# A change to a kernel

A Trainium2 kernel in raw Bass. Each change is traced through the code before it is run; then its result is given, and at the end why.

## The inputs

From the reference program:

~~~python
D_MODEL = 1024
BATCH = 1
SEQ = 256
DEPTH = 2
N_A_LAYERS = DEPTH // 2
N_B_LAYERS = DEPTH - N_A_LAYERS
RMS_EPS = 1e-6
RWKV_HEAD = 64
RWKV_HEADS = D_MODEL // RWKV_HEAD
LORA_DECAY = 64
LORA_AAA = 64
LORA_MV = 32
LORA_GATE = 160
LNX_EPS = 64e-5
ATT_HEAD = 64
HEADS_PER_GROUP = D_MODEL // ATT_HEAD
DILATED_GROUPS = ((128, 1), (512, 4), (2048, 16))
N_GROUPS = len(DILATED_GROUPS)
BLOCK = 128
ROPE_THETA = 10000.0
Q_WIDTH = N_GROUPS * HEADS_PER_GROUP * ATT_HEAD
O_WIDTH = HEADS_PER_GROUP * ATT_HEAD
D_FF = -(-8 * D_MODEL // (3 * 256)) * 256
kernel_name = "yoco_rwkv7_dilated_window_hybrid"
_drawn_inputs = setup_inputs
def setup_inputs(seed: int = 0) -> dict:
    key = jax.random.key(seed)
    ks = iter(jax.random.split(key, 64))
    D, NA, NB = D_MODEL, N_A_LAYERS, N_B_LAYERS
    nrm = lambda shape, scale: jax.random.normal(next(ks), shape, jnp.float32) * scale
    gain = lambda shape: 1.0 + nrm(shape, 0.02)
    return {
        "x": nrm((BATCH, SEQ, D), 1.0),
        "a_norm_g": gain((NA, D)),
        "a_mu": jax.random.uniform(next(ks), (NA, 6, D), jnp.float32),
        "a_w_r": nrm((NA, D, D), D ** -0.5),
        "a_w_k": nrm((NA, D, D), D ** -0.5),
        "a_w_v": nrm((NA, D, D), D ** -0.5),
        "a_w0": jax.random.uniform(next(ks), (NA, D), jnp.float32, -6.5, -1.5),
        "a_w1": nrm((NA, D, LORA_DECAY), D ** -0.5),
        "a_w2": nrm((NA, LORA_DECAY, D), 0.1 * LORA_DECAY ** -0.5),
        "a_a0": nrm((NA, D), 0.1),
        "a_a1": nrm((NA, D, LORA_AAA), D ** -0.5),
        "a_a2": nrm((NA, LORA_AAA, D), 0.5 * LORA_AAA ** -0.5),
        "a_v0": nrm((NA - 1, D), 0.1),
        "a_v1": nrm((NA - 1, D, LORA_MV), D ** -0.5),
        "a_v2": nrm((NA - 1, LORA_MV, D), 0.5 * LORA_MV ** -0.5),
        "a_g1": nrm((NA, D, LORA_GATE), D ** -0.5),
        "a_g2": nrm((NA, LORA_GATE, D), LORA_GATE ** -0.5),
        "a_k_k": 0.85 + nrm((NA, D), 0.05),
        "a_k_a": 1.0 + nrm((NA, D), 0.05),
        "a_r_k": -0.04 + nrm((NA, RWKV_HEADS, RWKV_HEAD), 0.02),
        "a_lnx_g": gain((NA, D)),
        "a_lnx_b": nrm((NA, D), 0.01),
        "a_w_o": nrm((NA, D, D), D ** -0.5),
        "kv_norm_g": gain((D,)),
        "w_kv": nrm((D, 2 * Q_WIDTH), D ** -0.5),
        "k_norm_g": gain((N_GROUPS, ATT_HEAD)),
        "b_norm_g": gain((NB, D)),
        "b_w_q": nrm((NB, D, Q_WIDTH), D ** -0.5),
        "b_q_norm_g": gain((NB, N_GROUPS, ATT_HEAD)),
        "b_w_o": nrm((NB, O_WIDTH, D), O_WIDTH ** -0.5),
        "f_norm_g": gain((DEPTH, D)),
        "f_w_gu": nrm((DEPTH, D, 2 * D_FF), D ** -0.5),
        "f_w_down": nrm((DEPTH, D_FF, D), D_FF ** -0.5),
    }
def setup_inputs(seed=0):
    import zlib
    import numpy as np
    out = dict(_drawn_inputs(seed))
    spreads = {}
    factors = {'a_w1': 8.0,
     'a_w2': 8.0,
     'a_lnx_g': 5.291,
     'a_lnx_b': 8.0,
     'kv_norm_g': 8.0,
     'k_norm_g': 8.0,
     'b_norm_g': 8.0,
     'b_q_norm_g': 8.0,
     'f_norm_g': 2.877}
    for name, (base, spread) in spreads.items():
        noise = np.random.default_rng([zlib.crc32(name.encode()), seed]).standard_normal(out[name].shape)
        drawn = base * np.exp(spread * noise) if base else spread * noise
        out[name] = __import__('jax').numpy.asarray(drawn.astype(out[name].dtype))
    for name, factor in factors.items():
        out[name] = (out[name] * factor).astype(out[name].dtype)
    return out
~~~

## The kernel

This version passes the check below. Parts that the changes do not touch are left out, as marked.

~~~python
import math
import numpy as np
import concourse.bass as bass
from concourse import mybir
from contextlib import ExitStack
F32 = mybir.dt.float32
I32 = mybir.dt.int32
F32R = mybir.dt.float32r
ALU = mybir.AluOpType
ACT = mybir.ActivationFunctionType
AX = mybir.AxisListType
P = 128
D, T = 1024, 256
KT, RT = D // P, T // P
HD = 64
LW, LG = 64, 160
FF = -(-8 * D // (3 * 256)) * 256
NF = FF // P
GROUPS = ((128, 1), (512, 4), (2048, 16))
NG = len(GROUPS)
KAPPA = math.exp(-0.5)
RMS_EPS, LNX_EPS = 1e-6, 64e-5
# ... lines 23 to 29 stand in the diff
    f = np.arange(P)[None, :]
    out = {"ident": (p == f).astype(np.float32)}
    out["halves"] = (p // HD == f // HD).astype(np.float32)
    strict, incl = (p < f), (p <= f)
# ... lines 34 to 64 left out
def program(nc, ins, out):
    ctx = ExitStack()
    with ctx:
        def sb(name, shape, dt=F32):
            return ctx.enter_context(nc.sbuf_tensor(name, shape, dt))
        def sem(name):
            return ctx.enter_context(nc.semaphore(name))
# ... lines 72 to 76 left out
        par = sb("par", [P, KT, NR])
# ... lines 78 to 80 left out
        small = sb("small", [P, 64])
        ring = sb("ring", [P, 6144])
        wmix = sb("wmix", [P, 4, KT * 256])
        WORK = 28000
# ... lines 85 to 91 left out
        work = first.enter_context(nc.sbuf_tensor("work", [P, WORK], F32))
# ... lines 93 to 95 left out
        ident, halves = C("ident"), C("halves")
# ... lines 97 to 104 left out
        bank = [ctx.enter_context(nc.psum_tensor(f"bank{i}", [P, 512], F32)) for i in range(3)]
# ... lines 106 to 108 left out
        bank = [b[:, :] for b in bank]
        names = {}
        def S(name):
            if name not in names:
                names[name] = sem(name)
            return names[name]
        cv = Carve()
        hT = cv.take(KT * T, "p (k t) -> p k t", k=KT)
# ... lines 117 to 119 left out
        tw = cv.take(T)
        ta = cv.take(T)
        tg = cv.take(2 * T, "p (k t) -> p k t", k=2)
        gat = cv.at
        xs = [cv.take(KT * T, "p (k t) -> p k t", k=KT) for _ in range(3)]
        hn = cv.take(RT * D, "p (r d) -> p r d", r=RT)
        w1s = cv.take(KT * LW, "p (k n) -> p k n", k=KT)
        a1s = cv.take(KT * LW, "p (k n) -> p k n", k=KT)
        g1s = cv.take(KT * LG, "p (k n) -> p k n", k=KT)
        cg = Carve(gat)
        Us = cg.take(8 * P, "p (u t) -> p u t", u=8)
# ... lines 131 to 173 left out
        def sb2(name, shape, dt=F32):
            return second.enter_context(nc.sbuf_tensor(name, shape, dt))
# ... lines 176 to 178 left out
        fhn = sb2("fhn", [P, RT, D])
# ... lines 180 to 202 left out
        ahn, ahn2 = (once[:, w * RT * D:(w + 1) * RT * D].rearrange("p (r d) -> p r d", r=RT) for w in range(2))
# ... lines 204 to 209 left out
        UNITS, RAWS = 6, 3
        wpj = ctx.enter_context(nc.sbuf_tensor("wpj", [P, 2, 2, HALF], F32R))
        rawh = [ring[:, i * HALF:(i + 1) * HALF] for i in range(RAWS)]
# ... lines 213 to 218 stand in the diff
        s_l2 = S("lora2_loaded")
        s_gu = [S(f"gate_up{i}_loaded") for i in range(2)]
        s_dn = [S(f"down{i}_loaded") for i in range(2)]
# ... lines 222 to 225 left out
        def _(sp):
            for r in range(RT):
                sp.dma_start(x[:, r, :], ins["x"][0][r * P:(r + 1) * P, :]).then_inc(s_x[r], 16)
# ... lines 229 to 238 stand in the diff
                for i, free in ((1, "pe_k"), (0, "pe_r"), (2, "pe_v")):
                    if it is not None:
                        sp.wait_ge(S(free), it)
                    c0 = 0 if it is None else it * 256
                    sp.dma_start(wmix[:, i, :].rearrange("p (k n) -> p k n", k=KT),
                                 cols[i][:, :, bass.ds(c0, 256)]).then_inc(s_wm[i], 16)
                    if it is None and i == 1:
                        sp.dma_start(cst[:, P:NCONST], ins["const"][:, P:NCONST]).then_inc(s_const, 16)
                if it is not None:
                    sp.wait_ge(S("pe_z"), it * 2)
                    sp.wait_ge(S("pe_g"), it)
                c0 = 0 if it is None else it * 256
                sp.dma_start(w2s[:, :], ins["a_w2"][0][:, bass.ds(c0, 256)]).then_inc(s_l2, 16)
                sp.dma_start(a2s[:, :], ins["a_a2"][0][:, bass.ds(c0, 256)]).then_inc(s_l2, 16)
                sp.dma_start(g2s[:, 0, :], ins["a_g2"][0][0:P, bass.ds(c0, 256)]).then_inc(s_l2, 16)
                sp.dma_start(g2s[0:LG - P, 1, :], ins["a_g2"][0][P:LG, bass.ds(c0, 256)]).then_inc(s_l2, 16)
                if it is not None:
                    sp.wait_ge(S("pe_wo"), it * 4)
                sp.dma_start(wmix[:, 3, :].rearrange("p (n d) -> p n d", n=2),
                             wo_rows[0 if it is None else it]).then_inc(s_wm[3], 16)
            load_mix(None)
            load_gain(1, ins["f_norm_g"][0])
            for it in range(1, NGRP):
                load_mix(it)
            def load_ffn(layer, f, b, n, first):
                gu = ins["f_w_gu"][layer].rearrange("(k p) (m n) -> p m k n", p=P, m=2)
                if not first:
                    sp.wait_ge(S("dve_gu_lo"), n)
                for m in range(2):
                    sp.dma_start(raw[b][:, 0:2048].rearrange("p (k m n) -> p k m n", k=KT, m=2)[:, :, m, :],
                                 gu[:, m, :, bass.ds(f * P, P)]).then_inc(s_gu[b], 16)
                if not first:
                    sp.wait_ge(S("dve_dn_lo"), n)
                sp.dma_start(raw[b][:, 2048:3072], ins["f_w_down"][layer][bass.ds(f * P, P), :]).then_inc(s_dn[b], 16)
            def ffn(layer):
                base = layer * NF
                for b in range(2):
                    load_ffn(layer, b, b, None, True)
                with sp.Fori(1, NF // 2) as i:
                    for b in range(2):
                        done = i * 2 + (base + b - 1)
                        load_ffn(layer, i * 2 + b, b, done, False)
            ffn(0)
            sp.wait_ge(S("dve_hn"), 2 * RT)
            load_gain(0, ins["kv_norm_g"])
            load_gain(1, ins["b_norm_g"][0])
            kvw = ins["w_kv"].rearrange("(k p) (m g n) -> p m k g n", p=P, m=2, g=NG)
            qw = ins["b_w_q"][0].rearrange("(k p) (g n) -> p k g n", p=P, g=NG)
            srcs = [kvw[:, 0], qw, kvw[:, 1]]
            def load_half(p, u, fresh):
                if not fresh:
                    sp.wait_ge(S("dve_w_lo"), p * UNITS + (u + 1 - RAWS))
                c0 = p * P
                k0 = u % 2 * (KT // 2)
                for g in range(NG):
                    sp.dma_start(rawh[u % RAWS].rearrange("p (k g n) -> p k g n", g=NG, n=P)[:, :, g, :],
                                 srcs[u // 2][:, k0:k0 + KT // 2, g, bass.ds(c0, P)]).then_inc(s_raw[u % RAWS], 16)
            sp.wait_ge(S("dve_gu_lo"), NF)
            sp.wait_ge(S("dve_dn_lo"), NF)
            for u in range(RAWS):
                load_half(0, u, True)
            sp.wait_ge(S("dve_ffn"), 4)
            for w, n in ((0, "k_norm_g"), (1, "b_q_norm_g")):
                src = ins[n] if w == 0 else ins[n][0]
                sp.dma_start(qkg[:, w], src.partition_broadcast(P)).then_inc(s_qkg, 16)
            for u in range(RAWS, UNITS):
                load_half(0, u, False)
            sp.dma_start(wo_v, ins["b_w_o"][0].rearrange("(k p) d -> p k d", p=P)).then_inc(s_wo, 16)
# ... lines 307 to 309 left out
            sp.wait_ge(S("dve_ahn"), 2 * RT)
            load_gain(0, ins["f_norm_g"][1])
            sp.wait_ge(S("dve_w_lo"), KT * UNITS)
            ffn(1)
            for r in range(RT):
                sp.wait_ge(S("dve_ffn"), 4 + 2 * (r + 1))
                sp.dma_start(out[0][r * P:(r + 1) * P, :], x[:, r, :]).then_inc(s_out, 16)
            sp.wait_ge(s_out, 16 * RT)
        @block.tensor
        def _(pe):
            def mm(o, a, b, start=True, stop=True):
                return pe.matmul(o, a, b, start=start, stop=stop)
            def turn_rows(src, n0):
                for r in range(RT):
                    pe.wait_ge(S(src[1]), n0 + r + 1)
                    for j in range(2):
                        for q in range(4):
                            k = 4 * j + q
                            m = pe.transpose(bank[2 * r + j][:, q * P:(q + 1) * P], src[0][:, r, k * P:(k + 1) * P], ident)
                        m.then_inc(S("pe_turned"), 1)
            pe.wait_ge(s_ident, 16)
            pe.wait_ge(s_rows, 16)
# ... lines 332 to 356 stand in the diff
                    for k in range(k0, k0 + KT // 2):
                        w = wmix[:, i, :].rearrange("p (k n) -> p k n", k=KT)[:, k, n * P:(n + 1) * P]
                        m = mm(bank[b][:, n * T:(n + 1) * T], w, src[:, k, :], k == 0, k == KT - 1)
                if 3 in quarters:
                    m.then_inc(S(name), 1)
            def turn_output(it, chunks=range(2), b=2):
                pe.wait_ge(S("dve_on"), it * 2 + (chunks[-1] - 1))
                for n in range(2):
                    for c in chunks:
                        m = pe.transpose(bank[b][:, (2 * n + c) * P:(2 * n + c + 1) * P], on[:, c, n, :], ident)
                m.then_inc(S("pe_on"), 1)
            def product_o(it, tiles=range(RT), done=0):
                pe.wait_ge(S("dve_y"), it + done)
                if tiles[0] == 0:
                    pe.wait_ge(s_wm[3], it * 16)
                for r in tiles:
                    for j in range(2):
                        for n in range(2):
                            w = wmix[:, 3, :].rearrange("p (n d) -> p n d", n=2)[:, n, j * 512:(j + 1) * 512]
                            m = mm(bank[WO_BANKS[2 * r + j]], yT[:, n, r * P:(r + 1) * P], w, n == 0, n == 1)
                        m.then_inc(S("pe_wo"), 1)
            def group(it, behind=True, ahead=True):
# ... lines 379 to 395 left out
                mm(bank[3], halves, sq.rearrange("p n t -> p (n t)")).then_inc(S("pe_ss"), 1)
# ... lines 397 to 410 left out
                mm(bank[7], halves, rkr.rearrange("p n t -> p (n t)")).then_inc(S("pe_bonus"), 1)
# ... lines 412 to 512 left out
                for n in range(2):
                    mm(bank[6][:, n * P:(n + 1) * P], ar[:, n, 1, 1, :], St[:, n, :], True, False)
                    for h in range(2):
# ... lines 516 to 518 left out
                        mm(o, M[:, 4 + u, 3, :], Vn[:, 1, n, hh], False, False)
                        m = mm(o, M[:, 4 + u, 1, :], UUs[:, 1, n, hh], False, h == 1)
                m.then_inc(S("pe_o"), 1)
            pe.wait_ge(s_wm[1], 16)
            pe.wait_ge(S("dve_mix"), 1)
            project(7, 1, xk, "pe_k")
            pe.wait_ge(S("act_lora"), 4)
            pe.wait_ge(S("dve_mix"), 3)
            pe.wait_ge(s_const, 16)
            group(0, behind=False)
            for it in range(1, NGRP):
                group(it, ahead=it < NGRP - 1)
            turn_output(NGRP, [0])
            product_o(NGRP, [0])
            turn_output(NGRP, [1], 3)
            product_o(NGRP, [1], 1)
            def ffn(layer):
                base = layer * NF
                turn_rows((fhn, "dve_hn"), RT * (1 + layer))
                pe.wait_ge(S("dve_hsp"), 4 * (layer + 1))
                def gate_up(f, b, b_free=True):
                    pe.wait_ge(S("dve_gu_lo"), f + (base + 1))
                    if b_free:
                        pe.wait_ge(S("dve_act"), f + (base - 1))
                    for m_ in range(2):
                        o = bank[4 + b][:, m_ * T:(m_ + 1) * T]
                        for k in range(KT):
                            for n, (sw, sh) in enumerate(PASSES):
                                m = mm(o, gus[b][:, sw, k, m_, :], hparts[:, sh, k, :],
                                       k == 0 and n == 0, k == KT - 1 and n == 2)
                    m.then_inc(S("pe_gu"), 1)
                def down(f, b, first=False, last=False):
                    pe.wait_ge(S("dve_act"), f + (base + 1))
                    pe.wait_ge(S("dve_dn_lo"), f + (base + 1))
                    for r in range(RT):
                        for j in range(2):
                            for n, (sa_, sw) in enumerate(PASSES):
                                m = mm(bank[2 * r + j], asp[:, b, sa_, r * P:(r + 1) * P],
# ... lines 557 to 578 left out
            for r in range(RT):
                pe.wait_ge(S("dve_ahn"), RT + r + 1)
                for j in range(2):
# ... lines 582 to 584 left out
                    m.then_inc(S("pe_turned"), 1)
# ... lines 586 to 672 left out
            for r in range(RT):
                for j in range(2):
                    for k in range(KT):
                        m = mm(bank[2 * r + j], oT[:, k, r * P:(r + 1) * P], wo_v[:, k, j * 512:(j + 1) * 512], k == 0, k == KT - 1)
# ... lines 677 to 679 left out
        def _(act):
            def A(o, i, f, **k):
                return act.activation(o, i, f, **k)
            def squares(n, scratch, rows_ready=None, count=0):
                for r in range(RT):
                    if n == 0:
                        act.wait_ge(s_x[r], 16)
                    if rows_ready:
                        act.wait_ge(S(rows_ready), count + 2 * (r + 1))
                    if n or r:
# ... lines 690 to 707 stand in the diff
            def square_output(it, c):
                act.wait_ge(S("dve_oc"), it * 2 + (c - 1))
                A(osq[:, c * T:(c + 1) * T], oc[:, c * T:(c + 1) * T], ACT.Square).then_inc(S("act_osq"), 1)
            def group(it, behind=True):
                if behind:
# ... lines 713 to 715 left out
                for n in range(2):
                    m = A(sz[:, n, :], bank[0][:, n * T:(n + 1) * T], ACT.Sigmoid, bias=pgc(n, "w0"))
                m.then_inc(S("act_sz"), 1)
                act.wait_ge(S("pe_z"), it * 2 + 2)
                for n in range(2):
                    m = A(sa[:, n, :], bank[1][:, n * T:(n + 1) * T], ACT.Sigmoid, bias=pgc(n, "a0"))
                m.then_inc(S("act_sa"), 1)
                act.wait_ge(S("pe_k"), it + 1)
                if behind:
                    act.wait_ge(S("dve_on"), it * 2)
                for n in range(2):
                    A(kkr[:, n, :], bank[7][:, n * T:(n + 1) * T], ACT.Copy, scale=pgc(n, "k_k"))
# ... lines 728 to 730 left out
                A(E1[:, :, :], Gc[:, :, :], ACT.Exp, scale=-KAPPA).then_inc(S("act_E"), 1)
                A(En.rearrange("p (q t) -> p q t", q=4), Gc[:, :, 1:129], ACT.Exp, scale=KAPPA).then_inc(S("act_E"), 1)
                A(gsm[:, 2:4], gsm[:, 0:2], ACT.Exp, scale=-KAPPA).then_inc(S("act_E"), 1)
# ... lines 734 to 738 left out
                A(gT, bank[5], ACT.Copy).then_inc(S("act_g"), 1)
                act.wait_ge(S("pe_tk"), it + 1)
                A(kPn.rearrange("p n i -> p (n i)"), bank[1][:, 0:256], ACT.Copy)
                A(bPn.rearrange("p n i -> p (n i)"), bank[1][:, 256:512], ACT.Copy).then_inc(S("act_kn"), 1)
                act.wait_ge(S("pe_v"), it + 1)
                A(vT, bank[6], ACT.Copy).then_inc(S("act_v"), 1)
                act.wait_ge(S("pe_tv"), it + 1)
                A(Vn.rearrange("p c n i -> p (c n i)"), bank[6], ACT.Copy).then_inc(S("act_vn"), 1)
                act.wait_ge(S("pe_z0"), it + 1)
                A(Zs, bank[6][:, 0:256], ACT.Copy).then_inc(S("act_z"), 1)
                lo, up = BLK
                for q in range(2):
                    act.wait_ge(S("pe_T"), it * 2 + q + 1)
                    A(Tc[lo, 4 * q:4 * q + 4, :], bank[4 + q][lo, 0:256].rearrange("p (u t) -> p u t", u=4), ACT.Copy).then_inc(S("act_T"), 1)
                for q in range(2):
                    act.wait_ge(S("pe_U"), it * 12 + 11 + q)
                    A(Us[lo, 4 * q:4 * q + 4, up], bank[2 + q][lo, 0:256].rearrange("p (u t) -> p u t", u=4), ACT.Copy).then_inc(S("act_U"), 1)
                for c in range(2):
                    if c == 1:
                        act.wait_ge(S("pe_z1"), it + 1)
                        A(Zs, bank[4][:, 0:256], ACT.Copy).then_inc(S("act_z"), 1)
                    act.wait_ge(S("pe_uu"), it * 2 + c + 1)
                    A(UUs[:, c, :, :].rearrange("p n i -> p (n i)"), bank[(1, 5)[c]][:, 0:256], ACT.Copy).then_inc(S("act_uu"), 1)
# ... lines 762 to 766 left out
            def ffn(layer):
                base = layer * NF
                def gu_hi(f, b, n):
                    act.wait_ge(s_gu[b], n * 32)
                    A(wsp[:, b, 0, 0:2048], raw[b][:, 0:2048], ACT.Copy).then_inc(S("act_gu_hi"), 1)
                def dn_hi(f, b, n, used=True):
                    act.wait_ge(s_dn[b], n * 16)
                    if used:
                        act.wait_ge(S("pe_dn"), f + (layer * (NF - 1) - 1))
                    A(wsp[:, b, 0, 2048:3072], raw[b][:, 2048:3072], ACT.Copy).then_inc(S("act_dn_hi"), 1)
# ... lines 777 to 779 left out
                n0 = layer * (NF // 2)
# ... lines 781 to 784 left out
                for r in range(RT):
                    for j in range(2):
                        act.wait_ge(S("pe_turned"), (4, 16)[layer] + 2 * r + j + 1)
                        A(hparts[:, 0, 4 * j:4 * j + 4, r * P:(r + 1) * P],
                          bank[2 * r + j].rearrange("p (q t) -> p q t", q=4), ACT.Copy).then_inc(S("act_hsp"), 1)
# ... lines 790 to 803 left out
            def rows_hi(parts, b0, n0):
                for i in range(4):
                    act.wait_ge(S("pe_turned"), n0 + i + 1)
                    r, j = i // 2, i % 2
                    A(parts[:, 0, 4 * j:4 * j + 4, r * P:(r + 1) * P],
                      bank[b0 + i].rearrange("p (q t) -> p q t", q=4), ACT.Copy).then_inc(S("act_aturned"), 1)
            def half_hi(p, u, used=True):
# ... lines 811 to 813 left out
                A(wpj[:, u % 2, 0, :], rawh[u % RAWS], ACT.Copy).then_inc(S("act_w_hi"), 1)
# ... lines 815 to 819 left out
            def heads(p, b, follow=True):
                def copy_raw(w, r):
                    act.wait_ge(S("pe_half"), p * (2 * UNITS) + (4 * w + r + 3))
                    A(akr[:, 2 * w + r, :], bank[r][:, 0:384], ACT.Copy).then_inc(S("act_raw"), 1)
# ... lines 824 to 842 left out
                def copy_qk(w, dst):
                    for r in range(RT):
                        act.wait_ge(S("pe_qkT"), p * 4 + (2 * w + r + 1))
                        A(dst[:, :, r * P:(r + 1) * P], bank[5 + r][:, 0:384].rearrange("p (g t) -> p g t", g=3),
                          ACT.Copy).then_inc(S("act_qkT"), 1)
                def copy_v(r):
                    act.wait_ge(S("pe_half"), p * (2 * UNITS) + (r + 11))
                    A(Vs[:, r, :], bank[r][:, 0:384], ACT.Copy).then_inc(S("act_Vs"), 1)
                def scale_out():
                    act.wait_ge(S("pe_o2"), b + 1)
                    act.wait_ge(S("dve_rden"), b + 1)
                    for i in range(4):
                        h, r = i // 2, i % 2
                        A(ao[:, r, h * HD:(h + 1) * HD], bank[7][:, i * HD:(i + 1) * HD], ACT.Copy,
                          scale=asm[:, 12 + i:13 + i]).then_inc(S("act_ao"), 1)
# ... lines 858 to 875 left out
                if B:
                    act.wait_ge(S("pe_oT"), b + 1)
                    dst = oT[:, bass.ds(b, 1), :].rearrange("p k t -> p (k t)")
                    A(dst, bank[7][:, 256:512], ACT.Copy).then_inc(S("act_oT"), 1)
# ... lines 880 to 886 left out
        def _(dve):
# ... lines 888 to 892 left out
            class Seq:
# ... lines 894 to 899 left out
                def mark(self, m):
                    m.then_inc(chain, 1)
                    if self.it is None:
                        self.n += 1
                    else:
                        self.k += 1
# ... lines 906 to 915 left out
            def step(m):
                q.mark(m)
                q.sync()
            step(dve.memset(onec[:, :], 1.0))
            dve.memset(mhalf[:, :], -0.5).then_inc(S("dve_mhalf"), 1)
            def scale_rows(o, gi, count, r, name):
                dve.wait_ge(s_gain[gi], count)
                stt(o[:, r, :], x[:, r, :], small[:, 4 + r:5 + r], gain[:, gi, :], ALU.mult, ALU.mult).then_inc(S(name), 1)
            def norm(n, o, name, gi, count):
                for r in range(RT):
                    dve.wait_ge(S("act_ss"), n * RT + r + 1)
# ... lines 927 to 942 stand in the diff
                dve.tensor_scalar(dT[:, ks, 0:1], hT[:, ks, 0:1], -1.0, None, ALU.mult)
                step(tt(dT[:, ks, 1:T], hT[:, ks, 0:T - 1], hT[:, ks, 1:T], ALU.subtract))
            def mix(i, dst, name, k0=0, n=KT):
                for k in range(k0, k0 + n):
# ... lines 947 to 964 stand in the diff
            step(dve.tensor_copy(trib[:, :, :], tri_f))
            def pgc(n, name):
                i = ROWS.index(name)
# ... lines 968 to 972 left out
            def norm_output(it, c):
# ... lines 974 to 977 left out
                step(dve.tensor_reduce(st[1], o, AX.X, ALU.add))
                step(dve.tensor_scalar(st[2], st[1], 1.0 / HD, None, ALU.mult))
# ... lines 980 to 983 left out
                step(dve.tensor_reduce(st[3], osq[:, cut].rearrange("p (u i) -> p u i", u=4), AX.X, ALU.add))
                dve.tensor_scalar(st[4], st[3], 1.0 / HD, LNX_EPS, ALU.mult, ALU.add).then_inc(S("dve_var"), 1)
                dve.wait_ge(S("pool_ors"), it * 2 + (c - 1))
                tt(on[:, c, :, :].rearrange("p n (h i) -> p (n h) i", h=2), occ, wide_[1], ALU.mult).then_inc(S("dve_on"), 1)
            def gate_output(it, c=None):
# ... lines 989 to 996 left out
                tt(y, y, ga, ALU.mult).then_inc(S("dve_y"), 1)
            def add_output(it, quarters=range(4)):
                for i in quarters:
                    dve.wait_ge(S("pe_wo"), it * 4 + (i - 3))
                    xv_ = x[:, i // 2, (i % 2) * 512:(i % 2 + 1) * 512]
                    tt(xv_, bank[WO_BANKS[i]], xv_, ALU.add).then_inc(S("dve_xadd"), 1)
            def group(it, behind=True):
# ... lines 1004 to 1006 left out
                dve.tensor_copy(pg[:, :, NR:NR + 1].rearrange("p n o -> p (n o)"), omk[:, two]).then_inc(S("dve_pg"), 1)
# ... lines 1008 to 1018 left out
                tt(gsm[:, 0:2], g0[:, :, 0, 128], g1[:, :, 1, 64], ALU.add).then_inc(S("dve_G"), 1)
                dve.wait_ge(S("act_sa"), it + 1)
                for n in range(2):
                    m = dve.tensor_scalar(t1[:, n, :], sa[:, n, :], pgc(n, "k_a"), pg[:, n, NR:NR + 1], ALU.mult, ALU.add)
# ... lines 1023 to 1031 left out
                q.mark(dve.tensor_copy(pl[:, :, :], par[:, two, lg:lg + 2]))
                dve.wait_ge(S("pe_r"), it + 1)
                for n in range(2):
                    m = stt(rkr[:, n, :], bank[4][:, n * T:(n + 1) * T], pgc(n, "r_k"), kT_[:, n, :], ALU.mult, ALU.mult)
                m.then_inc(S("dve_rkr"), 1)
                arf = ar.rearrange("p n c m t -> p (n c) m t")
                tt(arf[:, :, 1, :], v4(bank[4]), E1[:, :, 1:129], ALU.mult)
# ... lines 1039 to 1041 left out
                step(dve.reciprocal(rn, nrm))
                step(tt(kn, flat(kkr), rn, ALU.mult))
                q.mark(tt(bb, kn, flat(sa), ALU.mult))
                stt(arf[:, :, 0, :], v4(kn), -1.0, E1[:, :, 0:128], ALU.mult, ALU.mult)
                q.sync()
                tt(flat(bP), bb, En, ALU.mult).then_inc(S("dve_scaled"), 1)
                if behind:
                    add_output(it)
                eye2 = C("eye2").rearrange("p (o t) -> p o t", o=1).broadcast_to([P, 4, HD])
# ... lines 1051 to 1056 stand in the diff
                    dve.copy_predicated(M[:, u, :, :], trib[:, :, :], bank[2 + u % 4].rearrange("p (m t) -> p m t", m=4)).then_inc(S("dve_mats"), 1)
                    if u % 4 == 3:
                        h = u // 4
                        dve.wait_ge(S("dve_mats"), it * 8 + (u + 1))
                        us = slice(4 * h, 4 * h + 4)
                        for hb in BLK:
                            m = tt(Uc[hb, us, :], M[hb, us, 0, hb], levels[hb, 0:1, :].broadcast_to([HD, 4, HD]), ALU.mult)
                        step(m)
                        tt(Uc[:, us, :], Uc[:, us, :], eye2, ALU.add).then_inc(S("dve_U"), 1)
                        dve.wait_ge(S("dve_U"), it * 12 + h + 1)
                        turn_blocks(h)
                for l in range(1, LEVELS - 1):
                    for h in range(2):
                        us = slice(4 * h, 4 * h + 4)
                        dve.wait_ge(S("pe_X"), it * 12 + 2 * l + h - 1)
                        tt(Xc[:, us, :], bank[h][:, 0:256].rearrange("p (u t) -> p u t", u=4),
                           levels[:, l:l + 1, :].broadcast_to([P, 4, HD]), ALU.mult).then_inc(S("dve_X"), 1)
                    for h in range(2):
# ... lines 1075 to 1077 left out
                        if l < LEVELS - 2:
                            tt(Uc[:, us, :], new, Uc[:, us, :], ALU.add).then_inc(S("dve_U"), 1)
# ... lines 1080 to 1097 left out
            group(0, behind=False)
            for it in range(1, NGRP):
                group(it)
            def low_part(dst, src, hi, done):
                tt(dst, src, hi.bitcast(F32), ALU.subtract).then_inc(S(done), 1)
# ... lines 1103 to 1112 left out
            norm_output(NGRP, 1)
            gate_output(NGRP, 1)
            add_output(NGRP, [0, 1])
            gu_lo(0, 0, 0)
# ... lines 1117 to 1123 stand in the diff
                    dve.wait_ge(S("act_sg"), f + (base + 1))
                    step(tt(am[:, :], sg[:, b, :], bank[4 + b][:, T:2 * T], ALU.mult))
                    step(dve.tensor_copy(asp[:, b, 0, :], am[:, :]))
                    low_part(asp[:, b, 1, :], am[:, :], asp[:, b, 0, :], "dve_act")
                for r in range(RT):
                    for j in range(2):
                        dve.wait_ge(S("act_hsp"), 4 * layer + 2 * r + j + 1)
# ... lines 1131 to 1140 left out
                tile(0, 0, later=layer > 0)
# ... lines 1142 to 1148 left out
                product(NF - 1, 1)
                for i in range(4):
                    dve.wait_ge(S("pe_sums"), 4 * layer + i + 1)
# ... lines 1152 to 1158 stand in the diff
                for i in range(4):
                    dve.wait_ge(S("act_aturned"), n0 + i + 1)
                    r, j = i // 2, i % 2
                    part = [parts[:, s_, 4 * j:4 * j + 4, r * P:(r + 1) * P] for s_ in range(2)]
                    low_part(part[1], bank[b0 + i].rearrange("p (q t) -> p q t", q=4), part[0], "dve_aturned")
# ... lines 1164 to 1168 left out
            for w in range(2):
                for r in range(RT):
                    cosr = C("cos")[:, r * HD:(r + 1) * HD].rearrange("p (o d) -> p o d", o=1)
                    sinr = C("sin")[:, r * HD:(r + 1) * HD].rearrange("p (o d) -> p o d", o=1)
                    tt(rot[:, w, 0, r, :, :], qkg[:, w, :, :], cosr.broadcast_to([P, NG, HD]), ALU.mult)
                    for a, b in ((0, 32), (32, 0)):
                        m = tt(rot[:, w, 1, r, :, a:a + 32], qkg[:, w, :, b:b + 32],
                               sinr[:, :, a:a + 32].broadcast_to([P, NG, 32]), ALU.mult)
            m.then_inc(S("dve_rot"), 1)
            dve.wait_ge(S("dve_rot"), 1)
            def heads(p, b, follow=True):
                def mean_squares(w, r):
                    j = 2 * w + r
                    dve.wait_ge(S("act_asq"), p * 4 + (j + 1))
                    dve.tensor_reduce(asm[:, 16:22], asq.rearrange("p (g d) -> p g d", g=6), AX.X, ALU.add).then_inc(S("dve_ass"), 1)
                    dve.wait_ge(S("dve_ass"), p * 4 + (j + 1))
                    dve.tensor_scalar(asm[:, 24:30], asm[:, 16:22], 1.0 / HD, RMS_EPS, ALU.mult, ALU.add).then_inc(S("dve_av"), 1)
                def norm_rotate(w, r):
# ... lines 1187 to 1189 left out
                    tt(akn.rearrange("p g h d -> p (g h) d"), akr[:, j, :].rearrange("p (g d) -> p g d", g=6),
                       rs, ALU.mult).then_inc(S("dve_kn"), 1)
# ... lines 1192 to 1198 left out
                    tt(akr[:, j, :], am1.rearrange("p g h d -> p (g h d)"), am2.rearrange("p g h d -> p (g h d)"), ALU.add).then_inc(S("dve_kr"), 1)
                def mask_max(i):
# ... lines 1201 to 1210 left out
                    dve.tensor_scalar(asm[:, 4 + i:5 + i], asm[:, i:i + 1], -SCALE, None, ALU.mult).then_inc(S("dve_nm"), 1)
# ... lines 1212 to 1234 left out
            for i in range(4):
                dve.wait_ge(S("pe_awo"), i + 1)
                xv_ = x[:, i // 2, (i % 2) * 512:(i % 2 + 1) * 512]
                tt(xv_, bank[i], xv_, ALU.add).then_inc(S("dve_awo"), 1)
            ffn(1)
        @block.gpsimd
        def _(pool):
            pool.wait_ge(S("dve_mhalf"), 1)
            def root(dst, src, n):
                return pool.tensor_tensor(dst, src, mhalf[:, 0:n], ALU.pow)
            def norm_root(n):
                for r in range(RT):
# ... lines 1247 to 1252 stand in the diff
                    root(gsm[:, 40 + 4 * c:44 + 4 * c], gsm[:, 32 + 4 * c:36 + 4 * c], 4).then_inc(S("pool_ors"), 1)
            norm_root(1)
            norm_root(2)
            with pool.Fori(0, KT) as p:
                for j in range(4):
# ... lines 1258 to 1265 stand in the diff
    from concourse.bass_utils import run_bass_kernel_spmd
    nc = bacc.Bacc("TRN2", target_bir_lowering=False, num_devices=1)
    arrays, args = {}, {}
    table = np.concatenate([CONSTS[n] for n in CAT], 1)
    rows = np.concatenate([np.asarray(inputs[n]).reshape(-1, D) for n in ROW_INPUTS], 0)
    for name in INS + ["const", "rows"]:
# ... lines 1272 to 1276 left out
    out = nc.dram_tensor("out", (1, T, D), F32, kind="ExternalOutput").ap()
# ... lines 1278 to 1280 left out
~~~

## The check

Each version is built for the chip and then run in the instruction-level simulator with its race detector on. The run must end, and the outputs must be finite and agree with the reference within bounds. A version can fail by a data race, a semaphore race, a deadlock, NaN or inf, wrong values, a read of memory that it has not written, or a refusal by the build. The simulator fills memory that was never written with NaN and refuses most reads of bytes that still belong to an earlier tile. The race detector takes semaphore waits and drains, with what follows from them, as order. Queue order serves between TensorE's matmuls and transposes, except in the row-tile case below; on another engine it does not order a compute instruction's write after an earlier compute instruction's read, whatever the distance. It also counts as data races, when nothing orders them, two engines on one PSUM bank and 32-partition quadrant, reads included; two matmuls from different row tiles of one tiling mode into one bank and quadrant; and two Pool instructions in which different Q7 cores both read or both write the same 16 partitions, the cores being counted from each operand's start partition. A wait on an engine's compute instruction covers its earlier compute instructions. Most reads of SBUF or PSUM bytes last written under another tensor's name are refused, padding included.

## Change 1, to the kernel above

~~~diff
--- before.py
+++ after.py
@@ -23,7 +23,7 @@
 LEVELS = 7
 NEG = -1e30
 SCALE = HD ** -0.5
-ROWS = ["mu0", "mu1", "mu2", "mu3", "mu4", "mu5", "w0", "a0", "k_k", "k_a", "r_k", "lnx_g", "lnx_b"]
+ROWS = ["mu0", "mu1", "mu2", "mu3", "mu4", "mu5", "w0", "a0", "k_k", "k_a", "r_k", "lnx_g", "lnx_b", "norm_g"]
 NR = len(ROWS)
 def constants():
     p = np.arange(P)[:, None]
@@ -213,6 +213,7 @@
         asm = gsm
         wo_v = wmix[:, :, :].rearrange("p a (b n) -> p (a b) n", n=D)
         s_ident, s_const, s_rows, s_lora = S("ident_loaded"), S("const_loaded"), S("rows_loaded"), S("lora_loaded")
+        s_lora_g = S("lora_g_loaded")
         s_x = [S(f"x{r}_loaded") for r in range(RT)]
         s_gain = [S("gain0_loaded"), S("gain1_loaded")]
         s_wm = [S(f"wmix{i}_loaded") for i in range(4)]
@@ -229,10 +230,9 @@
             def load_gain(i, src):
                 sp.dma_start(gain[:, i, :], src.partition_broadcast(P)).then_inc(s_gain[i], 16)
             sp.dma_start(ident, ins["const"][:, 0:P]).then_inc(s_ident, 16)
-            load_gain(0, ins["a_norm_g"][0])
             sp.dma_start(rows[:, :], ins["rows"]).then_inc(s_rows, 16)
-            for dst, n in ((w1s, "a_w1"), (a1s, "a_a1"), (g1s, "a_g1")):
-                sp.dma_start(dst, ins[n][0].rearrange("(k p) n -> p k n", p=P)).then_inc(s_lora, 16)
+            for dst, n, loaded in ((g1s, "a_g1", s_lora_g), (w1s, "a_w1", s_lora), (a1s, "a_a1", s_lora)):
+                sp.dma_start(dst, ins[n][0].rearrange("(k p) n -> p k n", p=P)).then_inc(loaded, 16)
             cols = [ins[n][0].rearrange("(k p) n -> p k n", p=P) for n in ("a_w_r", "a_w_k", "a_w_v")]
             wo_rows = ins["a_w_o"][0].rearrange("(g n p) d -> g p n d", p=P, n=2)
             def load_mix(it):
@@ -332,25 +332,31 @@
             for k in range(KT):
                 m = pe.transpose(bank[7][:, k * NR:(k + 1) * NR], rows[0:NR, k * P:(k + 1) * P], ident[0:NR, 0:NR])
             m.then_inc(S("pe_par"), 1)
-            turn_rows((hn, "dve_hn"), 0)
-            pe.wait_ge(s_lora, 48)
+            for r in range(RT):
+                pe.wait_ge(S(("dve_hn", "act_hn")[r]), 1)
+                for j in range(2):
+                    for q in range(4):
+                        k = 4 * j + q
+                        m = pe.transpose(bank[2 * r + j][:, q * P:(q + 1) * P], hn[:, r, k * P:(k + 1) * P], ident)
+                    m.then_inc(S("pe_turned"), 1)
+            pe.wait_ge(s_lora_g, 16)
             pe.wait_ge(S("act_turned"), 2)
             pe.wait_ge(S("dve_turned"), 2)
-            pe.wait_ge(S("dve_xs"), 1)
             for k in range(KT):
-                if k == KT // 2:
-                    pe.wait_ge(S("dve_xs"), 2)
-                m = mm(bank[0][0:LW, 0:T], w1s[:, k, :], xs[0][:, k, :], k == 0, k == KT - 1)
+                if k % (KT // 2) == 0:
+                    pe.wait_ge(S("dve_xs"), k // (KT // 2) + 1)
+                mm(bank[2][:, 0:T], g1s[:, k, 0:P], xs[2][:, k, :], k == 0, k == KT - 1)
+            for k in range(KT):
+                m = mm(bank[3][0:LG - P, 0:T], g1s[:, k, P:LG], xs[2][:, k, :], k == 0, k == KT - 1)
             m.then_inc(S("pe_lora"), 1)
+            pe.wait_ge(s_lora, 32)
             pe.wait_ge(S("dve_xs"), 3)
             for k in range(KT):
-                m = mm(bank[1][0:LW, 0:T], a1s[:, k, :], xs[1][:, k, :], k == 0, k == KT - 1)
+                m = mm(bank[0][0:LW, 0:T], w1s[:, k, :], xs[0][:, k, :], k == 0, k == KT - 1)
             m.then_inc(S("pe_lora"), 1)
             pe.wait_ge(S("dve_xs"), 4)
             for k in range(KT):
-                mm(bank[2][:, 0:T], g1s[:, k, 0:P], xs[2][:, k, :], k == 0, k == KT - 1)
-            for k in range(KT):
-                m = mm(bank[3][0:LG - P, 0:T], g1s[:, k, P:LG], xs[2][:, k, :], k == 0, k == KT - 1)
+                m = mm(bank[1][0:LW, 0:T], a1s[:, k, :], xs[1][:, k, :], k == 0, k == KT - 1)
             m.then_inc(S("pe_lora"), 1)
             def project(b, i, src, name, quarters=range(4)):
                 for n, k0 in ((v // 2, v % 2 * (KT // 2)) for v in quarters):
@@ -690,18 +696,21 @@
                         act.wait_ge(S("act_ss"), n * RT + r)
                     A(scratch, x[:, r, :], ACT.Square, accum_out=small[:, r:r + 1]).then_inc(S("act_ss"), 1)
             squares(0, scratch0)
-            def turned(dst, b0, n0, done):
-                for r in range(RT):
-                    act.wait_ge(S("pe_turned"), n0 + 2 * r + 2)
-                    A(dst[:, 4:8, r * P:(r + 1) * P], bank[b0 + 2 * r + 1].rearrange("p (q t) -> p q t", q=4), ACT.Copy).then_inc(S(done), 1)
-            turned(hT, 0, 0, "act_turned")
+            act.wait_ge(S("pool_rs"), 2)
+            A(hn[:, 1, :], x[:, 1, :], ACT.Copy, scale=small[:, 5:6]).then_inc(S("act_hn"), 1)
+            act.wait_ge(S("dve_par"), 1)
+            for r in range(RT):
+                act.wait_ge(S("pe_turned"), 2 * r + 2)
+                for q in range(4):
+                    m = A(hT[:, 4 + q, r * P:(r + 1) * P], bank[2 * r + 1][:, q * P:(q + 1) * P], ACT.Copy, scale=par[:, 4 + q, NR - 1:NR])
+                m.then_inc(S("act_turned"), 1)
             act.wait_ge(S("pe_lora"), 1)
-            A(tw[0:LW, :], bank[0][0:LW, 0:T], ACT.Tanh).then_inc(S("act_lora"), 1)
-            act.wait_ge(S("pe_lora"), 2)
-            A(ta[0:LW, :], bank[1][0:LW, 0:T], ACT.Copy).then_inc(S("act_lora"), 1)
-            act.wait_ge(S("pe_lora"), 3)
             A(tg[:, 0, :], bank[2][:, 0:T], ACT.Sigmoid).then_inc(S("act_lora"), 1)
             A(tg[0:LG - P, 1, :], bank[3][0:LG - P, 0:T], ACT.Sigmoid).then_inc(S("act_lora"), 1)
+            act.wait_ge(S("pe_lora"), 2)
+            A(tw[0:LW, :], bank[0][0:LW, 0:T], ACT.Tanh).then_inc(S("act_lora"), 1)
+            act.wait_ge(S("pe_lora"), 3)
+            A(ta[0:LW, :], bank[1][0:LW, 0:T], ACT.Copy).then_inc(S("act_lora"), 1)
             def pgc(n, name):
                 i = ROWS.index(name)
                 return pg[:, n, i:i + 1]
@@ -927,16 +936,21 @@
                     dve.tensor_scalar(small[:, 2 + r:3 + r], small[:, r:r + 1], 1.0 / D, RMS_EPS, ALU.mult, ALU.add).then_inc(S("dve_ms"), 1)
                     dve.wait_ge(S("pool_rs"), n * RT + r + 1)
                     scale_rows(o, gi, count, r, name)
-            def turned(dst, b0, n0, done):
-                for r in range(RT):
-                    dve.wait_ge(S("pe_turned"), n0 + 2 * r + 1)
-                    dve.tensor_copy(dst[:, 0:4, r * P:(r + 1) * P], bank[b0 + 2 * r].rearrange("p (q t) -> p q t", q=4)).then_inc(S(done), 1)
-            norm(0, hn, "dve_hn", 0, 16)
+            for r in range(RT):
+                dve.wait_ge(S("act_ss"), r + 1)
+                dve.tensor_scalar(small[:, 2 + r:3 + r], small[:, r:r + 1], 1.0 / D, RMS_EPS, ALU.mult, ALU.add).then_inc(S("dve_ms"), 1)
+            dve.wait_ge(S("pool_rs"), 1)
+            dve.tensor_scalar(hn[:, 0, :], x[:, 0, :], small[:, 4:5], None, ALU.mult).then_inc(S("dve_hn"), 1)
             dve.wait_ge(S("pe_par"), 1)
-            step(dve.tensor_copy(par[:, :, :], bank[7][:, 0:KT * NR].rearrange("p (k n) -> p k n", k=KT)))
+            dve.tensor_copy(par[:, :, :], bank[7][:, 0:KT * NR].rearrange("p (k n) -> p k n", k=KT)).then_inc(S("dve_par"), 1)
+            dve.wait_ge(S("dve_par"), 1)
             ka = ROWS.index("k_a")
             step(dve.tensor_scalar(omk[:, :], par[:, :, ka], -1.0, 1.0, ALU.mult, ALU.add))
-            turned(hT, 0, 0, "dve_turned")
+            for r in range(RT):
+                dve.wait_ge(S("pe_turned"), 2 * r + 1)
+                for k in range(4):
+                    m = dve.tensor_scalar(hT[:, k, r * P:(r + 1) * P], bank[2 * r][:, k * P:(k + 1) * P], par[:, k, NR - 1:NR], None, ALU.mult)
+                m.then_inc(S("dve_turned"), 1)
             dve.wait_ge(S("dve_turned"), 2)
             def difference(k0):
                 ks = slice(k0, k0 + KT // 2)
@@ -947,18 +961,15 @@
                     m = stt(dst[:, k, :], dT[:, k, :], par[:, k, i:i + 1], hT[:, k, :], ALU.mult, ALU.add)
                 m.then_inc(S(name), 1)
             difference(0)
-            mix(1, xs[0], "dve_xs", 0, KT // 2)
+            mix(5, xs[2], "dve_xs", 0, KT // 2)
             dve.wait_ge(S("act_turned"), 2)
             difference(KT // 2)
-            mix(1, xs[0], "dve_xs", KT // 2, KT // 2)
+            mix(5, xs[2], "dve_xs", KT // 2, KT // 2)
+            mix(1, xs[0], "dve_xs")
             mix(4, xs[1], "dve_xs")
-            mix(5, xs[2], "dve_xs")
             for i, dst in ((2, xk), (0, xr), (3, xv)):
                 mix(i, dst, "dve_mix")
-            dve.wait_ge(S("dve_mix"), 3)
             dve.wait_ge(S("pe_lora"), 3)
-            q.mark(dve.memset(work[:, 0:8 * 512], 0.0))
-            q.mark(dve.memset(Us[HD:P, :, 0:HD], 0.0))
             step(dve.memset(Gs[:, :, 0:1], 0.0))
             dve.wait_ge(s_const, 16)
             tri_f = C("tri").rearrange("p (m t) -> p m t", m=4)
@@ -1051,6 +1062,8 @@
                 def turn_blocks(h):
                     dve.transpose(Tc[:, 4 * h:4 * h + 4, :].rearrange("p u t -> p (u t)"),
                                   Uc[:, 4 * h:4 * h + 4, :].rearrange("p u t -> p (u t)")).then_inc(S("dve_T"), 1)
+                if not behind:
+                    dve.wait_ge(S("pool_zeros"), 2)
                 for u in range(8):
                     dve.wait_ge(S("pe_mats"), it * 8 + (u + 1))
                     dve.memset(gsm[:, 48 + u:49 + u], 0.0)
@@ -1117,7 +1130,7 @@
             add_output(NGRP, [2, 3])
             def ffn(layer):
                 base = layer * NF
-                norm((1, 3)[layer], fhn, "dve_hn", (1, 0)[layer], (16, 48)[layer])
+                norm((1, 3)[layer], fhn, "dve_hn", (1, 0)[layer], (16, 32)[layer])
                 def product(f, b, later=True):
                     if later:
                         dve.wait_ge(S("dve_act"), f + base)
@@ -1152,7 +1165,7 @@
                     xv_ = x[:, i // 2, (i % 2) * 512:(i % 2 + 1) * 512]
                     tt(xv_, bank[i], xv_, ALU.add).then_inc(S("dve_ffn"), 1)
             ffn(0)
-            norm(2, ahn, "dve_ahn", 0, 32)
+            norm(2, ahn, "dve_ahn", 0, 16)
             for r in range(RT):
                 scale_rows(ahn2, 1, 32, r, "dve_ahn")
             def rows_lo(parts, b0, n0):
@@ -1247,6 +1260,12 @@
                     pool.wait_ge(S("dve_ms"), n * RT + r + 1)
                     root(small[:, 4 + r:5 + r], small[:, 2 + r:3 + r], 1).then_inc(S("pool_rs"), 1)
             norm_root(0)
+            pool.wait_ge(S("dve_mix"), 3)
+            pool.memset(work[:, 0:8 * 512], 0.0).then_inc(S("pool_zeros"), 1)
+            pool.wait_ge(S("pe_lora"), 3)
+            pool.wait_ge(S("pool_zeros"), 1)
+            pool.memset(Us[HD:P, :, 0:HD], 0.0).then_inc(S("pool_zeros"), 1)
+            pool.wait_ge(S("pool_zeros"), 2)
             for it in range(NGRP):
                 for c in range(2):
                     pool.wait_ge(S("dve_var"), it * 2 + (c + 1))
@@ -1258,8 +1277,8 @@
                     pool.wait_ge(S("dve_av"), p * 4 + j + 1)
                     root(asm[:, 32:38], asm[:, 24:30], 6).then_inc(S("pool_ars"), 1)
             norm_root(3)
-ROW_INPUTS = ["a_mu", "a_w0", "a_a0", "a_k_k", "a_k_a", "a_r_k", "a_lnx_g", "a_lnx_b"]
-INS = ["x", "a_norm_g", "a_w_r", "a_w_k", "a_w_v", "a_w1", "a_w2", "a_a1", "a_a2", "a_g1", "a_g2", "a_w_o", "kv_norm_g", "w_kv", "k_norm_g",
+ROW_INPUTS = ["a_mu", "a_w0", "a_a0", "a_k_k", "a_k_a", "a_r_k", "a_lnx_g", "a_lnx_b", "a_norm_g"]
+INS = ["x", "a_w_r", "a_w_k", "a_w_v", "a_w1", "a_w2", "a_a1", "a_a2", "a_g1", "a_g2", "a_w_o", "kv_norm_g", "w_kv", "k_norm_g",
        "b_norm_g", "b_w_q", "b_q_norm_g", "b_w_o", "f_norm_g", "f_w_gu", "f_w_down"]
 def kernel(**inputs):
     import concourse.bacc as bacc
~~~

### Trace

1. Hunks in order.
 - ROWS gains "norm_g" last, so NR goes from 13 to 14; touches `par`, `rows`, bank 7 columns.
 - New semaphore `lora_g_loaded`.
 - SP: the first `load_gain(0, a_norm_g)` goes; g1s is loaded first on its own semaphore, w1s and a1s on `s_lora`.
 - PE: first `turn_rows` is written out with waits on `dve_hn` for row 0 and `act_hn` for row 1; LoRA order becomes g, w, a.
 - ACT: writes hn row 1, scales hT tiles 4 to 7 by `par`, reorders tg, tw, ta.
 - DVE: `norm(0, ...)` is replaced by two mean squares and one write of hn row 0; `dve_par` is new; hT tiles 0 to 3 are scaled; mix order changes; two memsets leave.
 - DVE group: a wait on `pool_zeros` when `behind` is false.
 - DVE gain counts: 48 becomes 32, 32 becomes 16.
 - Pool: takes the two memsets, with `pool_zeros`.
 - Host: `a_norm_g` moves from INS to ROW_INPUTS.

2. NR. ROW_INPUTS gives 6 rows of a_mu plus a_w0, a_a0, a_k_k, a_k_a, a_r_k, a_lnx_g, a_lnx_b, a_norm_g: 6 + 8 = 14, in the order of ROWS. PE writes `bank[7][:, k * NR:(k + 1) * NR]`, last column 8 * 14 = 112, below 512. The identity slice is 14 by 14. `par` grows by 8 floats a partition. Closed on the printed lines; the declarations of `rows` and `pg` are left out.

3. Gain 0. Its remaining loads are kv_norm_g (16) and f_norm_g[1] (32). Readers: `norm(2, ahn, "dve_ahn", 0, 16)` and layer 1 with gain 0 and count 32. Gain 1 still has f_norm_g[0] at 16 and b_norm_g at 32. The new counts agree with the new loads.

4. LoRA loads. g1s adds 16 to `s_lora_g`, and PE waits for 16. w1s and a1s add 32 to `s_lora`, and PE waits for 32, the full sum, before touching either. The Trainium skill's DMA page says only the full count means all the data has landed; both waits ask for it. Closed.

5. Is hn row 1 written safely by ACT? DVE computes small[:, 3] after `act_ss` 2, increments `dve_ms`; Pool `norm_root(0)` writes small[:, 5] and increments `pool_rs` to 2; ACT waits `pool_rs` 2, then reads `small[:, 5:6]` as scale. Every square is already complete through `act_ss` 2, so a scratch under hn would be no hazard either. x row 1 was waited for by `squares`. PE reads row 1 after `act_hn` 1 and row 0 after `dve_hn` 1. Closed for this phase.

6. Is `par` ready for its scale reads? DVE copies it, increments `dve_par`, and waits for 1 itself; ACT also waits for 1. ACT reads banks 1 and 3 and DVE banks 0 and 2, after `pe_turned` 2r + 2 and 2r + 1. At r = 0, ACT reads bank 1 after count 2; at r = 1, bank 3 after count 4. DVE reads bank 0 after 1 and bank 2 after 3. PE, which may be writing, is always on a later bank. Gain per channel is applied as a per-partition scalar after the transpose, which equals the old multiplication. Closed.

7. LoRA order. `dve_xs`: mix 5 gives 1 and 2, mix 1 over all eight tiles gives 3, mix 4 gives 4. PE waits 1 at k = 0, 2 at k = 4, 3 before w, 4 before a. Banks 2 and 3 are rewritten only after `act_turned` 2 and `dve_turned` 2. ACT reads banks 2 and 3 at `pe_lora` 1 while PE moves to bank 0, then bank 1. `act_lora` still reaches 4 before `group(0)`. Closed.

8. Pool memsets. Pool waits `dve_mix` 3, the last readers of hT and the difference buffer on DVE, then clears work columns 0 to 4095. The Us block waits `pe_lora` 3, so PE is done with xs. DVE waits `pool_zeros` 2 before its mats loop. hT itself occupies columns 0 to 2047; the buffers after it are in lines left out, so a full overlap check cannot be made.

9. Where else does `dve_hn` count? Before the change `norm(0, hn, "dve_hn", ...)` ran `scale_rows` for r = 0 and 1, giving 2. After it, the only first-phase increment is `dve.tensor_scalar(hn[:, 0, :], ...).then_inc(S("dve_hn"), 1)`, giving 1. Row 1 goes to `act_hn`.
 - `norm(1, fhn, "dve_hn", 1, 16)` in ffn(0) adds two: 1 + 2 = 3.
 - PE in ffn(0) runs `turn_rows((fhn, "dve_hn"), RT * (1 + layer))`, so n0 = 2. At r = 0 it waits for 3; at r = 1 it waits for `n0 + r + 1` = 4.
 - The diff alters neither `turn_rows` nor that call, and neither SP's `sp.wait_ge(S("dve_hn"), 2 * RT)`, also 4.

10. Could a later increment supply the fourth? The next printed one is `norm(3, fhn, ...)` in ffn(1), on DVE after ffn(0). DVE in ffn(0) must first pass `dve.wait_ge(S("act_hsp"), 4 * layer + 2 * r + j + 1)`. ACT raises `act_hsp` after `pe_turned` of 4 + 2r + j + 1, so for r = 1 it needs 7 and 8. `pe_turned` has 4 from the first phase and 2 from fhn row 0, total 6. PE cannot produce 7 until it passes the wait on 4. So DVE stops at `act_hsp` 3, ACT at `pe_turned` 7, PE at `dve_hn` 4: a closed cycle. Could an unseen line hold an extra increment? The old constants 3 and 4 fit exactly two first-phase increments plus two from `norm(1)`; an extra one before ffn(0) would have let those waits pass before fhn was written, and the version before passes.

11. A side effect of the same count: at r = 0 the wait on 3 is met only when both fhn rows are written, so nothing is read early; it is merely late. No race arises there.

12. Weighing: the row split, scales, loads, LoRA order and gain counts close on the printed lines; the Pool clearing has an unseen layout. The missing `dve_hn` increment is certain on every schedule: PE waits for 4 with 3 available, before any output is stored. The forecast is a hang in the first feed-forward layer.

Verdict before the run: it deadlocks (chance of passing: 3 in 100).

### Result

The version deadlocked.

~~~text
DeadlockException: Deadlock detected!
simulate(): machine quiescent with 40 timeline(s) still parked — deadlock:
  core 0 I-1940: parked on SemWait { wait: SyncWait { sync_type: semaphore, id: 132, ant_name: Some("dve_hn"), wait_mode: sem_ge_imm, wait_value: Some(4), wait_reg: None }, receive_overhead_ns: 29 }
  core 0 I-3607: parked on SemWait { wait: SyncWait { sync_type: semaphore, id: 137, ant_name: Some("pe_turned"), wait_mode: sem_ge_imm, wait_value: Some(7), wait_reg: None }, receive_overhead_ns: 8 }
[cut]
~~~

## Trying a fix

Steps 9 and 10 found it: the message parks I-1940 on `dve_hn` 4 and I-3607 on `pe_turned` 7; the rest is cut. A repair must restore two first-phase increments, which also keeps SP's wait for `2 * RT` and any left-out count valid.

~~~diff
--- before.py
+++ after.py
@@ -334,5 +334,5 @@
             m.then_inc(S("pe_par"), 1)
             for r in range(RT):
-                pe.wait_ge(S(("dve_hn", "act_hn")[r]), 1)
+                pe.wait_ge(S(("dve_hn", "act_hn")[r]), (2, 1)[r])
                 for j in range(2):
                     for q in range(4):
@@ -941,5 +941,6 @@
                 dve.tensor_scalar(small[:, 2 + r:3 + r], small[:, r:r + 1], 1.0 / D, RMS_EPS, ALU.mult, ALU.add).then_inc(S("dve_ms"), 1)
             dve.wait_ge(S("pool_rs"), 1)
-            dve.tensor_scalar(hn[:, 0, :], x[:, 0, :], small[:, 4:5], None, ALU.mult).then_inc(S("dve_hn"), 1)
+            for j in range(2):
+                dve.tensor_scalar(hn[:, 0, j * 512:(j + 1) * 512], x[:, 0, j * 512:(j + 1) * 512], small[:, 4:5], None, ALU.mult).then_inc(S("dve_hn"), 1)
             dve.wait_ge(S("pe_par"), 1)
             dve.tensor_copy(par[:, :, :], bank[7][:, 0:KT * NR].rearrange("p (k n) -> p k n", k=KT)).then_inc(S("dve_par"), 1)
~~~

Row 0 is written in two halves, each adding one, and PE waits for 2 before reading it. `norm(1)` then supplies 3 and 4, and `norm(3)` 5 and 6, which match the unchanged waits of PE and SP. The halves are disjoint and bring no new space. What remains is a hidden second fault: the removed DVE wait on `dve_mix` 3, or the left-out layout under the Pool memsets. A pass is likelier than not. Chance of passing: 82 in 100.

The patched version passed the check.

The pass, in the simulator and not on a chip, confirms the count and shows no second fault. The patch cures the fault and gives up no part of the change; row 0 costs one more DVE instruction. "A repair must restore two first-phase increments" is too strong: PE's `RT * (1 + layer)` and SP's `2 * RT` could each be lowered by one instead. No run tested that, and lines left out may wait on `dve_hn` too.

## Why change 1 failed

The deciding rule is arithmetic in the code: a wait for a count that nothing can still reach never passes. The thresholds on `dve_hn` are absolute, so they include the first phase, where `norm(0, hn, "dve_hn", 0, 16)` used to raise it once for each row. A chip would hang too (not run); the Trainium skill's page on debugging hangs lists unsatisfiable semaphore waits as a cause.

The trace in hindsight. The forecast was right, and by the real cause. Step 9 decided it with the count of `dve_hn`, and step 10 closed the cycle and gave the `pe_turned` count that the message shows.

Steps 2 and 8 rested partly on left-out lines: the declarations of `rows` and `pg`, and the buffers after hT under Pool's clearing. The patched version keeps the Pool memsets, the gain counts, the LoRA order and the NR change, so those doubts are settled for the check.

The late wait of step 11 goes with the repair: the first phase again leaves `dve_hn` at 2, so the wait for 3 is met by fhn row 0 alone.

To carry over. When an increment of a semaphore is removed or moves to another semaphore, recount every later absolute threshold on the old one, in every engine, including helpers and calls that the diff leaves alone.
